# A change to a kernel

A Trainium2 kernel in Tile. Each change is traced through the code before it is run; then its result is given, and at the end why.

## The inputs

From the reference program:

~~~python
D_MODEL = 1024
BATCH = 1
SEQ = 1024
DEPTH = 1
DEC_BATCH = 8
DEC_SEQ = 4
PAST_LEN = 8192
PAGE_SIZE = 128
A_HEADS = 8
A_DK = 128
A_DV = D_MODEL // A_HEADS
A_WIDTH_K = A_HEADS * A_DK
A_WIDTH = A_HEADS * A_DV
A_CHUNK = 64
B_HEADS = 16
B_KV_HEADS = 2
B_GROUP = B_HEADS // B_KV_HEADS
B_HD = 64
B_WIDTH = B_HEADS * B_HD
B_KV_WIDTH = B_KV_HEADS * B_HD
WINDOW = 128
REL_BUCKETS = 32
REL_MAX_DIST = 128
PLE_DIM = 256
EPS = 1e-6
IN_SPLITS = (A_WIDTH_K, A_WIDTH_K, A_WIDTH, A_WIDTH, A_WIDTH,
             B_WIDTH, B_KV_WIDTH, B_KV_WIDTH, B_WIDTH, D_MODEL, D_MODEL)
IN_TOTAL = 2 * A_WIDTH_K + 3 * A_WIDTH + 2 * B_WIDTH + 2 * B_KV_WIDTH + 2 * D_MODEL
kernel_name = 'hgrn2_swa_sink_gated_parallel_decoder_step'
_drawn_inputs = setup_inputs
def setup_inputs(seed: int = 0) -> dict:
    key = jax.random.key(seed)
    ks = jax.random.split(key, 20)
    f32 = jnp.float32
    def nrm(k, shape, s):
        return jax.random.normal(k, shape, f32) * s
    return {
        'x_prompt': nrm(ks[0], (BATCH, SEQ, D_MODEL), 1.0),
        'x_sample': nrm(ks[1], (DEC_BATCH, DEC_SEQ, D_MODEL), 1.0),
        'state_hgrn': nrm(ks[2], (DEPTH, DEC_BATCH, A_HEADS, A_DK, A_DV), 0.5),
        'cache_swa_k': nrm(ks[3], (DEPTH, DEC_BATCH, WINDOW, B_KV_HEADS, B_HD), 1.0),
        'cache_swa_v': nrm(ks[4], (DEPTH, DEC_BATCH, WINDOW, B_KV_HEADS, B_HD), 1.0),
        'p_prompt': nrm(ks[5], (DEPTH, BATCH, SEQ, PLE_DIM), 1.0),
        'p_sample': nrm(ks[6], (DEPTH, DEC_BATCH, DEC_SEQ, PLE_DIM), 1.0),
        'norm_pre': 1.0 + nrm(ks[7], (DEPTH, D_MODEL), 0.05),
        'w_in': nrm(ks[8], (DEPTH, D_MODEL, IN_TOTAL), D_MODEL ** -0.5),
        'hgrn_lb': nrm(ks[9], (DEPTH + 1, A_WIDTH_K), 0.5),
        'hgrn_norm': 1.0 + nrm(ks[10], (DEPTH, A_WIDTH), 0.05),
        'attn_sink': nrm(ks[11], (DEPTH, B_HEADS), 0.5),
        'rel_bias': nrm(ks[12], (REL_BUCKETS, B_HEADS), 0.5),
        'w_pa': nrm(ks[13], (DEPTH, A_WIDTH, D_MODEL), A_WIDTH ** -0.5),
        'w_pb': nrm(ks[14], (DEPTH, B_WIDTH, D_MODEL), B_WIDTH ** -0.5),
        'w_o': nrm(ks[15], (DEPTH, D_MODEL, D_MODEL), D_MODEL ** -0.5),
        'norm_post': 1.0 + nrm(ks[16], (DEPTH, D_MODEL), 0.05),
        'w_ple': nrm(ks[17], (DEPTH, PLE_DIM, D_MODEL), PLE_DIM ** -0.5),
        'w_ple_gate': nrm(ks[18], (DEPTH, D_MODEL, D_MODEL), D_MODEL ** -0.5),
    }
def setup_inputs(seed=0):
    import zlib
    import numpy as np
    out = dict(_drawn_inputs(seed))
    spreads = {}
    factors = {'attn_sink': 8.0}
    for name, (base, spread) in spreads.items():
        noise = np.random.default_rng([zlib.crc32(name.encode()), seed]).standard_normal(out[name].shape)
        drawn = base * np.exp(spread * noise) if base else spread * noise
        out[name] = jnp.asarray(drawn.astype(out[name].dtype))
    for name, factor in factors.items():
        out[name] = (out[name] * factor).astype(out[name].dtype)
    return out
~~~

## The kernel

This version passes the check below. Parts that the changes do not touch are left out, as marked.

~~~python
import math
import numpy as np
import concourse.bass as bass
import concourse.tile as tile
from concourse import mybir
from concourse._compat import with_exitstack
from contextlib import ExitStack
F32 = mybir.dt.float32
F32R = mybir.dt.float32r
BF16 = mybir.dt.bfloat16
I32 = mybir.dt.int32
AF = mybir.ActivationFunctionType
ALU = mybir.AluOpType
PSUM = bass.MemoryType.PSUM
DRAM = bass.MemoryType.DRAM
P = 128
D = 1024
KT = 8
NTOK = 1056
NP = 1024
CH = 352
CHUNKS = ((0, 352), (352, 704), (704, 1056))
FIRST_CHUNKS = ((0, 256), (256, 512), (512, 768), (768, 1056))
NH = 8
NC = 8
EPS = 1e-6
NEG = -1.0e30
O_AQ, O_AF, O_AI, O_AOG, O_AZ = 0, 1024, 2048, 3072, 4096
O_BQ, O_BK, O_BV, O_BZ, O_GA, O_GB = 5120, 6144, 6272, 6400, 7424, 8448
C_ID = 0
C_MA = 128
C_MB = 208
C_M16 = 256
C_SEL = 272
C_VM = 336
C_SM = 344
C_W = C_SM + 2 * 160
def _buckets():
    n = np.arange(128)
    nf = np.maximum(n, 1).astype(np.float32)
    large = 16 + (np.log(nf / np.float32(16)) / np.float32(math.log(8.0)) * np.float32(16)).astype(np.int32)
    return np.where(n < 16, n, np.minimum(large, 31))
def _constants():
    c = np.zeros((P, C_W), np.float32)
# ... lines 45 to 70 left out
    for j in range(383):
        r = j - 127
        e[b[r] if 0 <= r < 128 else 32, j] = 1.0
    e4 = np.zeros((P, 160), np.float32)
    for tt in range(4):
# ... lines 76 to 79 left out
        for s in range(32):
            r = tt - s % 4
            if r >= 0:
                e4[tt * 32 + b[r], 128 + s] = 1.0
    return c, e, e4
@with_exitstack
def tile_decoder_step(ctx: ExitStack, tc: tile.TileContext, x_prompt, x_sample, state_hgrn, cache_k, cache_v,
                      p_prompt, p_sample, norm_pre, w_in, hgrn_lb, hgrn_norm, attn_sink, rel_bias, w_pa, w_pb,
                      w_o, norm_post, w_ple, w_ple_gate, cst_d, e_d, e4_d,
                      y_prompt, y_sample, st_prompt, st_sample, ok_prompt, ov_prompt, ok_sample, ov_sample):
    nc = tc.nc
    V, S, G, T, DM = nc.vector, nc.scalar, nc.gpsimd, nc.tensor, nc.sync
    ctx.enter_context(tc.manual_schedule(engines={mybir.EngineType.PE}))
    def opened(name, bufs=1, space=None, side="left"):
        es = ExitStack()
        kw = {"side": side} if space is None else {"space": space}
        return es.enter_context(tc.tile_pool(name=name, bufs=bufs, reuse_waits="tile", **kw)), es
    cp = ctx.enter_context(tc.tile_pool(name="cp", bufs=1))
    wp = ctx.enter_context(tc.tile_pool(name="wp", bufs=2))
    ep = ctx.enter_context(tc.tile_pool(name="ep", bufs=2))
    dp = ctx.enter_context(tc.tile_pool(name="dp", bufs=1, space=DRAM))
    psg = ctx.enter_context(tc.tile_pool(name="psg", bufs=3, space=PSUM))
    oa_d = [dp.tile([P, NTOK], F32, name=f"oa_d{h}") for h in range(NH)]
    ma_d = [dp.tile([P, NTOK], F32, name=f"ma_d{h}") for h in range(KT)]
    gb_d = [dp.tile([P, NTOK], F32, name=f"gb_d{h}") for h in range(KT)]
    rel_d = dp.tile([16, 384], F32, name="rel_d")
    cst = cp.tile([P, C_W], F32, name="cst")
    ident = cst[:, C_ID:C_ID + P]
    vec = cp.tile([P, 40], F32, name="vec")
    lbt = cp.tile([P, 4, NH], F32, name="lbt")
    sink = cp.tile([P, 16], F32, name="sink")
    ones = cp.tile([P, P], F32, name="ones")
    ssq = cp.tile([P, 9], F32, name="ssq")
    g_post, g_hgrn, g_pre = vec[:, 16:24], vec[:, 24:32], vec[:, 32:40]
    def rsqrt(dst_i, src, scale, tag, pool_):
        n = dst_i.shape[-1]
        a = pool_.tile([P, 16], F32, name=f"rs_a_{tag}", tag="rs_a")[:, :n]
        t = pool_.tile([P, 16], F32, name=f"rs_t_{tag}", tag="rs_t")[:, :n]
        V.tensor_scalar(a, src, scale, EPS, op0=ALU.mult, op1=ALU.add)
        V.tensor_scalar(dst_i, a.bitcast(I32), 1, None, op0=ALU.logical_shift_right)
        V.tensor_scalar(dst_i, dst_i, -1.0, float(0x5F3759DF), op0=ALU.mult, op1=ALU.add)
        y = dst_i.bitcast(F32)
        for _ in range(3):
            V.tensor_tensor(t, y, y, op=ALU.mult)
            V.scalar_tensor_tensor(t, t, -0.5, a, op0=ALU.mult, op1=ALU.mult)
            V.scalar_tensor_tensor(y, t, 1.5, y, op0=ALU.add, op1=ALU.mult)
        return y
    queues = [[], []]
    def enqueue(gen, delay=1, q=0):
        queues[q].append([gen, delay])
    def advance(item):
        d = item[1]
        if callable(d):
            if not d():
                return True
        else:
            item[1] = d - 1
            if item[1] > 0:
                return True
        try:
            item[1] = next(item[0]) or 1
        except StopIteration:
            return False
        return True
    def tick():
        for q in queues:
            if q and not advance(q[0]):
                q.pop(0)
    def drain():
        while any(queues):
            tick()
    wn = [0]
    def weights(srcs, kt=KT, low=None):
        i = wn[0]
        wn[0] += 1
        raw = wp.tile([P, NTOK], F32, name=f"raw{i}", tag="raw")
        raw3 = raw[:, :kt * P].rearrange("p (k m) -> p k m", k=kt)
        for dst, src in srcs:
            DM.dma_start(dst(raw3), src)
        wh = wp.tile([P, KT, P], F32R, name=f"wh{i}", tag="wh")
        wl = wp.tile([P, KT, P], F32R, name=f"wl{i}", tag="wl")
        S.copy(wh[:, :kt, :], raw3)
        (low or V).tensor_tensor(wl[:, :kt, :], raw3, wh[:, :kt, :], op=ALU.subtract)
        return wh, wl
    def w_cols(src, col, kt=KT, low=None):
        return weights([(lambda r: r, src[:, col:col + P].rearrange("(k p) m -> p k m", p=P))], kt, low)
    def w_strips(src, base, c):
        out = []
        for j in range(2):
            col = base + (c + 8 * j) * 64
            out.append((lambda r, j=j: r[:, :, 64 * j:64 * j + 64], src[:, col:col + 64].rearrange("(k p) m -> p k m", p=P)))
        return weights(out)
    def w_rows(i):
        return weights([(lambda r, j=j: r[64 * j:64 * j + 64],
                         w_pb[0, 512 * j:512 * j + 512, i * P:(i + 1) * P].rearrange("(k p) m -> p k m", p=64)) for j in range(2)])
    gn = [0]
    def gemm(w, xh, xl, epilogue, kt=KT, chunks=CHUNKS, quantum=8):
        wh, wl = w
        n = 0
        for lo, hi in chunks:
            gn[0] += 1
            ps = psg.tile([P, 512], F32, name=f"g{gn[0]}", tag="g")[:, :hi - lo]
            sl = slice(lo, hi)
            for k in range(kt):
                for m, (a, b) in enumerate(((wh, xh), (wh, xl), (wl, xh))):
                    T.matmul(ps, a[:, k, :], b(k)[:, sl], start=k == 0 and m == 0, stop=k == kt - 1 and m == 2)
                    n += 1
                    if n % quantum == 0 and not (k == kt - 1 and m == 2):
                        tick()
            epilogue(lo, sl, ps)
            tick()
    def rows(t):
        return lambda k: t[:, k, :]
    ap_, ap_es = opened("ap")
    uHt = ap_.tile([P, KT, NTOK], F32R, name="uH", tag="AH")
    uLt = ap_.tile([P, KT, NTOK], F32R, name="uL", tag="AL")
    uH, uL = rows(uHt), rows(uLt)
    st, st_es = opened("st")
    sps, sps_es = opened("stps", bufs=5, space=PSUM)
    raws = st.tile([40, P], F32, name="raws", bufs=1)
    rs_i = st.tile([P, 9], I32, name="rs_i", bufs=1)
    xts = []
    def load_x(i):
        r = P if i < 8 else 32
        xt = st.tile([P, D], F32, name=f"xt{i}", tag="xt", bufs=7)
        DM.dma_start(xt[:r], x_prompt[0, i * P:(i + 1) * P, :] if i < 8 else x_sample.rearrange("b t d -> (b t) d"))
        xts.append((xt, r))
    V.memset(ssq, 0.0)
    V.memset(ones, 1.0)
    S.dma_start(cst[:, :P], cst_d[:, :P])
    S.dma_start(raws[32:40], norm_pre.rearrange("l (h p) -> (l h) p", p=P))
    S.activation(ones[:, 0:1], ones[:, 0:1], AF.Square)
    load_x(0)
    load_x(1)
    first_w = [w_cols(w_in[0], O_AF, low=G)]
    G.dma_start(raws[0:16], hgrn_lb.rearrange("l (h p) -> (l h) p", p=P))
    G.dma_start(raws[16:24], norm_post.rearrange("l (h p) -> (l h) p", p=P))
    G.dma_start(raws[24:32], hgrn_norm.rearrange("l (h p) -> (l h) p", p=P))
    load_x(2)
    load_x(3)
    first_w.append(w_cols(w_in[0], O_AQ, low=G))
    for i in range(4, 9):
        load_x(i)
    DM.dma_start(cst[:, P:], cst_d[:, P:])
    DM.dma_start(sink, attn_sink.broadcast_to([P, 16]))
    def squares(i):
        xt, r = xts[i]
        sq = st.tile([P, D], BF16, name=f"sq{i}", tag="sq")
        S.activation(sq[:r], xt[:r], AF.Square, accum_out=ssq[:r, i:i + 1])
    def scales(i, n):
        y = rsqrt(rs_i[:, i:i + n], ssq[:, i:i + n], 1.0 / D, f"u{i}", st)
        for j in range(n):
            xt, r = xts[i + j]
            (V if i < 2 else G).tensor_scalar(xt[:r], xt[:r], y[:r, j:j + 1], None, op0=ALU.mult)
    def turn(p, q):
        pt = sps.tile([P, 2, 256], F32, name=f"xp{p}_{q}", tag="xp")
        for k in range(2):
            for j in range(2):
                T.transpose(pt[:, k, j * P:(j + 1) * P], xts[2 * p + j][0][:, (2 * q + k) * P:(2 * q + k + 1) * P], ident)
        dst = slice(256 * p, 256 * p + 256)
        for k in range(2):
            g = g_pre[:, 2 * q + k:2 * q + k + 1]
            S.activation(uHt[:, 2 * q + k, dst], pt[:, k, :], AF.Copy, scale=g)
            V.scalar_tensor_tensor(uLt[:, 2 * q + k, dst], pt[:, k, :], g, uHt[:, 2 * q + k, dst], op0=ALU.mult, op1=ALU.subtract)
    def turn_last():
        pt = sps.tile([P, 8, 32], F32, name="xp8", tag="xp")
        for k in range(KT):
            T.transpose(pt[:, k, :], xts[8][0][:32, k * P:(k + 1) * P], ident[:32, :32])
        ut = st.tile([P, 8, 32], F32, name="ut8", bufs=1)
        dst = slice(NP, NTOK)
        V.tensor_tensor(ut, pt, g_pre[:, :, None].broadcast_to([P, 8, 32]), op=ALU.mult)
        S.copy(uHt[:, :, dst], ut)
        V.tensor_tensor(uLt[:, :, dst], ut, uHt[:, :, dst], op=ALU.subtract)
    def x_rest():
        for p in range(1, 4):
            n = 2 if p < 3 else 3
            for i in range(2 * p, 2 * p + n):
                squares(i)
            scales(2 * p, n)
            for q in range(4):
                yield 1
                turn(p, q)
        turn_last()
    for i in range(2):
        squares(i)
        scales(i, 1)
    pv = sps.tile([P, 512], F32, name="pv", tag="xp")
    T.transpose(pv[:, :40], raws, ident[:40, :40])
    V.tensor_copy(vec, pv[:, :40])
    for q in range(4):
        turn(0, q)
    m = st.tile([P, NH], F32, name="lbm", bufs=1)
    V.tensor_tensor(m, vec[:, 0:8], vec[:, 8:16], op=ALU.max)
    for r in range(2):
        V.tensor_tensor(lbt[:, r, :], vec[:, 8 * r:8 * r + 8], m, op=ALU.subtract)
    S.activation(lbt[:, 0:2, :], lbt[:, 0:2, :], AF.Exp)
    V.tensor_tensor(lbt[:, 2, :], lbt[:, 0, :], lbt[:, 1, :], op=ALU.add)
    V.reciprocal(lbt[:, 2, :], lbt[:, 2, :])
    V.tensor_tensor(lbt[:, 2, :], lbt[:, 2, :], lbt[:, 0, :], op=ALU.mult)
    V.tensor_scalar(lbt[:, 3, :], lbt[:, 2, :], -1.0, 1.0, op0=ALU.mult, op1=ALU.add)
    lb, lb1 = lbt[:, 2, :], lbt[:, 3, :]
    hg = hps = None
    att = None
    ssl = slice(NP, NTOK)
    done = set()
    def until(*keys):
        return lambda: all(k in done for k in keys)
    pn = [0]
    def single(pool_=None, tag="s"):
        pn[0] += 1
        return (pool_ or hps).tile([P, 512], F32, name=f"b{pn[0]}", tag=tag, bufs=1)
    def double():
        pn[0] += 1
        return hps.tile([P, 1024], F32, name=f"d{pn[0]}", tag="d", bufs=2)
    def to_natural(src, dst, copy):
        b = double()
        for i in range(8):
            T.transpose(b[:, i * P:(i + 1) * P], src[:, i * P:(i + 1) * P], ident)
        copy(dst[:, 0:8, :], b.rearrange("p (i v) -> p i v", i=8))
        b = single()
        T.transpose(b[:32, :P], src[:, ssl], ident)
        return b
    def hgrn_proj(h, preloaded=()):
        c0 = h * P
        pre = list(preloaded)
        F = hg.tile([P, NTOK], F32, name=f"F{h}", tag="F")
        K = hg.tile([P, NTOK], F32, name=f"K{h}", tag="K")
        QP = hg.tile([P, 264, 10], F32, name=f"QP{h}", tag="QP")
        F4 = F.rearrange("p (b t) -> p b t", t=4)
        def ep_f(ci, sl, ps):
            S.activation(F[:, sl], ps, AF.Sigmoid)
            V.tensor_scalar(F[:, sl], F[:, sl], lb1[:, h:h + 1], lb[:, h:h + 1], op0=ALU.mult, op1=ALU.add)
            V.tensor_scalar(K[:, sl], F[:, sl], -1.0, 1.0, op0=ALU.mult, op1=ALU.add)
        def ep_q(ci, sl, ps):
            n = ps.shape[-1]
            sq = hg.tile([P, 512], F32, name=f"sq{h}_{ci}", tag="sz", bufs=2)[:, :n]
            S.activation(sq, ps, AF.Sigmoid)
            s4, p4 = (a.rearrange("p (b t) -> p b t", t=4) for a in (sq, ps))
            o = QP[:, ci // 4:(ci + n) // 4, :]
            V.tensor_tensor(o[:, :, 0:3], p4[:, :, 1:4], s4[:, :, 1:4], op=ALU.mult)
            V.tensor_tensor(o[:, :, 6:7], p4[:, :, 0:1], s4[:, :, 0:1], op=ALU.mult)
        if pre:
            wf, wq = pre
            for ch in FIRST_CHUNKS:
                gemm(wf, uH, uL, ep_f, chunks=(ch,))
                gemm(wq, uH, uL, ep_q, chunks=(ch,))
        else:
            gemm(w_cols(w_in[0], O_AF + c0), uH, uL, ep_f)
            gemm(w_cols(w_in[0], O_AQ + c0), uH, uL, ep_q)
        V.tensor_tensor(QP[:, :, 7:8], QP[:, :, 0:1], F4[:, :, 1:2], op=ALU.mult)
        V.tensor_tensor(QP[:, :, 3:5], QP[:, :, 1:3], F4[:, :, 2:4], op=ALU.mult)
        V.tensor_tensor(QP[:, :, 8:9], QP[:, :, 3:4], F4[:, :, 1:2], op=ALU.mult)
        V.tensor_tensor(QP[:, :, 5:6], QP[:, :, 4:5], F4[:, :, 2:3], op=ALU.mult)
        V.tensor_tensor(QP[:, :, 9:10], QP[:, :, 5:6], F4[:, :, 1:2], op=ALU.mult)
        vn = hg.tile([P, 9, P], F32, name=f"vn{h}", tag="vn")
        Gt = hg.tile([P, NTOK], F32, name=f"G{h}", tag="G")
        enqueue(hgrn_chain(h, F4, QP, K, vn, Gt), 2)
        vT = hg.tile([P, 2640], F32, name=f"vT{h}", tag="QP")[:, :NTOK]
        def ep_v(ci, sl, ps):
            S.copy(vT[:, sl], ps)
        def turn_v():
            b = to_natural(vT, vn, S.copy)
            S.copy(vn[:32, 8, :], b[:32, :P])
            done.add(("v", h))
            yield 1
        def ep_og(ci, sl, ps):
            S.activation(Gt[:, sl], ps, AF.Sigmoid)
        def ep_z(ci, sl, ps):
            sz = hg.tile([P, 512], F32, name=f"sz{h}_{ci}", tag="sz", bufs=2)[:, :CH]
            S.activation(sz, ps, AF.Sigmoid)
            V.scalar_tensor_tensor(sz, ps, g_hgrn[:, h:h + 1], sz, op0=ALU.mult, op1=ALU.mult)
            G.tensor_tensor(Gt[:, sl], Gt[:, sl], sz, op=ALU.mult)
        yield
        gemm(w_cols(w_in[0], O_AI + c0), uH, uL, ep_v)
        enqueue(turn_v(), 2, q=1)
        gemm(w_cols(w_in[0], O_AOG + c0), uH, uL, ep_og)
        gemm(w_cols(w_in[0], O_AZ + c0), uH, uL, ep_z)
        done.add(("z", h))
    def halves(ap, hh):
        v = ap.rearrange("p (b two h) -> p b two h", two=2, h=hh)
        return v[:, :, 0, :], v[:, :, 1, :]
    def hgrn_chain(h, F4, QP, K, vn, Gt):
        QE = hg.tile([P, NTOK], F32, name=f"QE{h}", tag="QE")
        RB = hg.tile([P, 64, 24], F32, name=f"RB{h}", tag="RB")
        Tb = hg.tile([P, 1056], F32, name=f"Tb{h}", tag="Tb")
        attD = hg.tile([P, NC, 32], F32, name=f"attD{h}", tag="attD")
        attS = hg.tile([32, 32], F32, name=f"attS{h}", tag="attS")
        S0 = hg.tile([P, 8, P], F32, name=f"S0{h}", tag="S0")
# ... lines 368 to 380 left out
        V.tensor_tensor(R3[:, :, 5, :], R3[:, :, 4, :], T44[:, :, 1:2].broadcast_to([P, 64, 4]), op=ALU.mult)
        yield 3
        bA = double()
        bB = double()
        for c in range(NC):
            for a in range(4):
                s0 = c * P + 32 * a
                T.matmul(bA[32 * a:32 * a + 32, P * c:P * c + 80], K[:, s0:s0 + 32], QP[:, s0 // 4:s0 // 4 + 8, :].rearrange("p b j -> p (b j)"),
                         start=True, stop=True, tile_position=(0, 32 * a))
        T.matmul(bB[:32, 384:464], K[:, ssl], QP[:, 256:264, :].rearrange("p b j -> p (b j)"), start=True, stop=True, tile_position=(0, 0))
        mA = cst[:, C_MA:C_MA + 80].rearrange("p (b j) -> p b j", j=10)
        bA4 = bA.rearrange("p (c x) -> p c x", c=NC)[:, :, 0:80].rearrange("p c (b j) -> p c b j", j=10)
# ... lines 393 to 397 left out
        for n, (lo, hi, t0) in enumerate(((6, 10, 0), (0, 3, 1), (3, 5, 2), (5, 6, 3))):
            mk = mA[:, :, lo:hi]
            if n == 0:
                V.tensor_tensor(aD4, bA4[:, :, :, lo:hi], mk[:, None].broadcast_to([P, NC, 8, hi - lo]), op=ALU.mult)
                V.tensor_tensor(aS3, bS3[:, :, lo:hi], mk[:32], op=ALU.mult)
            else:
                V.copy_predicated(aD4[:, :, :, t0:], mk.bitcast(I32)[:, None].broadcast_to([P, NC, 8, hi - lo]), bA4[:, :, :, lo:hi])
                V.copy_predicated(aS3[:, :, t0:], mk[:32].bitcast(I32), bS3[:, :, lo:hi])
# ... lines 406 to 408 left out
        V.tensor_tensor(T16, T8[:, :, 0], T8[:, :, 1], op=ALU.mult)
        for j, src in ((1, Q16[:, :, 1, :]), (2, R3[:, :, 3, :]), (3, R3[:, :, 5, :])):
            V.tensor_tensor(Q16[:, :, j, :], src, T44[:, :, 0:1].broadcast_to([P, 64, 4]), op=ALU.mult)
        yield 5
        for c in range(NC):
            for a in range(4):
                s0 = c * P + 32 * a
                T.matmul(bB[32 * a:32 * a + 32, 48 * c:48 * c + 48], K[:, s0:s0 + 32], RB[:, s0 // 16:s0 // 16 + 2, :].rearrange("p b j -> p (b j)"),
                         start=True, stop=True, tile_position=(0, 32 * a))
        K16 = K[:, :NP].rearrange("p (b j t) -> p b j t", j=4, t=4)
        V.tensor_tensor(K16[:, :, 0::2, :], K16[:, :, 0::2, :], T44[:, :, 1::2, None].broadcast_to([P, 64, 2, 4]), op=ALU.mult)
# ... lines 420 to 428 left out
        for hh in (16, 32, 64):
# ... lines 430 to 455 left out
            if hh == 16:
                m16 = cst[:, C_M16:C_M16 + 16].bitcast(I32)[:, None, :].broadcast_to([P, NC, 16])
                V.copy_predicated(attD[:, :, 16:32], m16, bB[:, 512:640].rearrange("p (c t) -> p c t", c=NC))
                for a in range(4):
                    r = slice(32 * a, 32 * a + 32)
                    S.copy(att[r, :, r], attD[r])
            elif hh == 32:
                for a in (0, 2):
                    S.copy(att[32 * a:32 * a + 32, :, 32 * a + 32:32 * a + 64],
                           bB[32 * a:32 * a + 32, 640:896].rearrange("p (c t) -> p c t", c=NC))
            else:
                S.copy(att[:64, :, 64:128], bD[:64].rearrange("p (c t) -> p c t", c=NC))
            yield 2
        TC = cur
        kn = hg.tile([P, 9, P], F32, name=f"kn{h}", tag="kn")
        kS = hg.tile([96, P], F32R, name=f"kS{h}", tag="kS")
        b = to_natural(K, kn, S.copy)
        S.copy(kS[0:32], b[:32, :P])
        V.tensor_tensor(kS[32:64], b[:32, :P], kS[0:32], op=ALU.subtract)
        V.tensor_copy(kS[64:96], b[:32, :P])
        yield 2
        while ("v", h) not in done:
            yield 1
        St = hg.tile([P, NC, P], F32, name=f"St{h}", tag="St")
        b = double()
        for c in range(NC):
            T.matmul(b[:, c * P:(c + 1) * P], kn[:, c, :], vn[:, c, :], start=True, stop=True)
        V.tensor_copy(St[:, 0, :], b[:, :P])
        for c in range(1, NC):
            V.scalar_tensor_tensor(St[:, c, :], St[:, c - 1, :], TC[:, c:c + 1], b[:, c * P:(c + 1) * P], op0=ALU.mult, op1=ALU.add)
        DM.dma_start(st_prompt[0, 0, h], St[:, NC - 1, :])
        vS = hg.tile([96, 8, P], F32R, name=f"vS{h}", tag="vS")
        vh = hg.tile([32, 2, P], F32R, name=f"vh{h}", tag="vh")
        S.copy(vh[:, 0, :], vn[:32, 8, :])
        V.tensor_tensor(vh[:, 1, :], vn[:32, 8, :], vh[:, 0, :], op=ALU.subtract)
        mV = cst[:32, C_VM:C_VM + 8][:, :, None].broadcast_to([32, 8, P])
        for i, part in enumerate((0, 0, 1)):
            G.tensor_tensor(vS[32 * i:32 * i + 32], vh[:, part:part + 1, :].broadcast_to([32, 8, P]), mV, op=ALU.mult)
        oi = hg.tile([P, 2, P], F32, name=f"oi{h}", tag="oi")
        b = single()
        for g in range(2):
            for bl in range(4):
                T.matmul(b[32 * bl:32 * bl + 32, g * P:(g + 1) * P], QE[:, ssl], S0[:, 4 * g + bl, :], start=True, stop=True,
                         tile_position=(0, 32 * bl))
        S.copy(oi, b[:, :256].rearrange("p (g v) -> p g v", g=2))
        yield 3
        ssh = hg.tile([P, 9], F32, name=f"ssh{h}", tag="ssh")
        V.memset(ssh, 1.0)
        junk = hg.tile([P, P], F32, name=f"junk{h}", tag="junk")
        bO = double()
        for c in range(NC):
            o = bO[:, c * P:(c + 1) * P]
            T.matmul(o, att[:, c, :], vn[:, c, :], start=True, stop=c == 0)
            if c > 0:
                T.matmul(o, QE[:, c * P:(c + 1) * P], St[:, c - 1, :], start=False, stop=True)
        for c in range(NC):
            S.activation(junk, bO[:, c * P:(c + 1) * P], AF.Square, accum_out=ssh[:, c:c + 1])
        bs = single()
        T.matmul(bs[:32, :P], attS, vn[:32, 8, :], start=True, stop=False, tile_position=(0, 0))
        for g in range(2):
            T.matmul(bs[:32, :P], cst[:, C_SEL + 32 * g:C_SEL + 32 * g + 32], oi[:, g, :], start=False, stop=g == 1, tile_position=(0, 0))
        S.activation(junk[:32], bs[:32, :P], AF.Square, accum_out=ssh[:32, 8:9])
        ri = hg.tile([P, 9], I32, name=f"ri{h}", tag="ri")
        y = rsqrt(ri, ssh, 1.0 / P, f"h{h}", hg)
        on = hg.tile([P, 9, P], F32, name=f"on{h}", tag="kn")
        for c in range(NC):
            S.activation(on[:, c, :], bO[:, c * P:(c + 1) * P], AF.Copy, scale=y[:, c:c + 1])
        S.activation(on[:32, 8, :], bs[:32, :P], AF.Copy, scale=y[:32, 8:9])
        yield 2
        b = double()
        for g in range(2):
            T.matmul(b[:, 512 * g:512 * g + 512], kS, vS[:, 4 * g:4 * g + 4, :], start=True, stop=True)
        for i in range(8):
            V.scalar_tensor_tensor(S0[:, i, :], S0[:, i, :], T4[:, 256 + i:257 + i], b[:, i * P:(i + 1) * P], op0=ALU.mult, op1=ALU.add)
        DM.dma_start(st_sample[0, :, h].rearrange("b d v -> d b v"), S0)
        yield 4
        while ("z", h) not in done:
            yield 1
        b = double()
        for c in range(NC):
# ... lines 536 to 542 left out
    hg, hg_es = opened("hg", side="right")
    att = hg.tile([P, NC, P], F32, name="att")
    G.memset(att, 0.0)
    for h in range(NH):
        proj = hgrn_proj(h, first_w if h == 0 else ())
        next(proj)
        if h == 0:
            assert len(queues[0]) == 1
            sps_es.close()
            st_es.close()
            hps, hps_es = opened("hps", space=PSUM)
        for _ in proj:
            pass
    kv, kv_es = opened("kv")
    KK = [kv.tile([P, NP], F32R, name=f"KK{j}") for j in range(2)]
    KL = [kv.tile([P, NP], F32R, name=f"KL{j}") for j in range(2)]
    KTs = kv.tile([P, 32], F32, name="KTs")
    vN = kv.tile([P, 9, P], F32, name="vN")
    for j in range(2):
        V.memset(KL[j][64 - 64 * j:128 - 64 * j].bitcast(F32), 0.0)
    kt = ep.tile([P, NTOK], F32, name="kt", tag="ep")
    vt = ep.tile([P, NTOK], F32, name="vt", tag="ep")
    def ep_k(ci, sl, ps):
        n = min(sl.stop, NP) - sl.start
        d = slice(sl.start, sl.start + n)
        S.copy(kt[:, sl], ps)
        for j in range(2):
            r = slice(64 * j, 64 * j + 64)
            o = slice(64 - 64 * j, 128 - 64 * j)
            S.copy(KK[j][r, d], kt[r, d])
            V.tensor_copy(KK[j][o, d], kt[r, d])
            V.tensor_tensor(KL[j][r, d], kt[r, d], KK[j][r, d], op=ALU.subtract)
        if sl.stop == NTOK:
            V.tensor_copy(KTs, kt[:, ssl])
    def ep_bv(ci, sl, ps):
        S.copy(vt[:, sl], ps)
    def turn_kv():
        setup = hg.tile([P, 64 * 24], F32, name="setup", tag="RB")
# ... lines 581 to 583 left out
        DM.dma_start(rb[:32], rel_bias)
        yield 1
        b = single()
        T.transpose(b[:, :P], kt[:, NP - P:NP], ident)
        T.transpose(b[:32, P:2 * P], kt[:, ssl], ident)
        ko = hg.tile([P, 2, P], F32, name="ko", tag="oi")
        S.copy(ko[:, 0, :], b[:, :P])
        S.copy(ko[:32, 1, :], b[:32, P:2 * P])
        DM.dma_start(ok_prompt[0, 0].rearrange("s k d -> s (k d)"), ko[:, 0, :])
        for i in range(8):
            DM.dma_start(ok_sample[0, i, 124:128].rearrange("s k d -> s (k d)"), ko[4 * i:4 * i + 4, 1, :])
        yield 3
        b = single()
        T.matmul(b[:16, :384], rb, e33, start=True, stop=True)
        V.tensor_copy(rel, b[:16, :384])
        DM.dma_start(rel_d, rel)
        yield until("vt")
        b = to_natural(vt, vN, S.copy)
        S.copy(vN[:32, 8, :], b[:32, :P])
        DM.dma_start(ov_prompt[0, 0].rearrange("s k d -> s (k d)"), vN[:, 7, :])
        for i in range(8):
            DM.dma_start(ov_sample[0, i, 124:128].rearrange("s k d -> s (k d)"), vN[4 * i:4 * i + 4, 8, :])
    gemm(w_cols(w_in[0], O_BK), uH, uL, ep_k)
    enqueue(turn_kv(), 2)
    gemm(w_cols(w_in[0], O_BV), uH, uL, ep_bv)
    done.add("vt")
    DM.dma_start(ok_sample[0, :, 0:124].rearrange("b s k d -> b (s k d)"), cache_k[0, :, 4:128].rearrange("b s k d -> b (s k d)"))
    DM.dma_start(ov_sample[0, :, 0:124].rearrange("b s k d -> b (s k d)"), cache_v[0, :, 4:128].rearrange("b s k d -> b (s k d)"))
    drain()
    hps_es.close()
    hg_es.close()
    oap, oap_es = opened("oa", side="right")
    oHs, oLs = [], []
    for h in range(NH):
        t = oap.tile([P, NTOK], F32, name=f"oar{h}", tag="oar", bufs=2)
        oHs.append(oap.tile([P, NTOK], F32R, name=f"oH{h}"))
        oLs.append(oap.tile([P, NTOK], F32R, name=f"oL{h}"))
        DM.dma_start(t, oa_d[h])
        S.copy(oHs[h], t)
        V.tensor_tensor(oLs[h], t, oHs[h], op=ALU.subtract)
    sgs = {}
    def gate_a(i):
        sg = ep.tile([P, NTOK], F32, name=f"sga{i}", tag="ep")
        sgs[i] = sg
        def ep_ga(ci, sl, ps):
            S.activation(sg[:, sl], ps, AF.Sigmoid)
        gemm(w_cols(w_in[0], O_GA + i * P), uH, uL, ep_ga)
    gate_a(0)
    for i in range(KT):
        if i + 1 < KT:
            gate_a(i + 1)
        def ep_pa(ci, sl, ps):
            V.tensor_tensor(sgs[i][:, sl], sgs[i][:, sl], ps, op=ALU.mult)
        gemm(w_cols(w_pa[0], i * P), lambda k: oHs[k], lambda k: oLs[k], ep_pa)
        DM.dma_start(ma_d[i], sgs[i])
    oap_es.close()
    obp, obp_es = opened("ob", side="right")
    o32 = [obp.tile([P, NTOK], F32, name=f"o32_{c}") for c in range(KT)]
    aw, aw_es = opened("aw", side="right")
    aps, aps_es = opened("aps", space=PSUM)
    qS = aw.tile([P, 8, 4, 8], F32, name="qS")
    zS = aw.tile([P, 8, 32], F32, name="zS")
    def attention(c, stk, zt):
        hank = aw.tile([P, 2, 256], F32, name=f"hank{c}", tag="hank")
        for j in range(2):
            src = rel_d[c + 8 * j:c + 8 * j + 1, 0:256]
            DM.dma_start(hank[:, j, :], bass.AP(src.tensor, src.offset, [[1, P], [1, 256]]))
        lgs, mxs = [], []
        def logits(hf, half):
            lg, mx = lgs[hf], mxs[hf]
            for j in range(2):
                b = aps.tile([P, 512], F32, name=f"lp{c}_{hf}_{half}_{j}", tag="lg", bufs=2)
# ... lines 656 to 683 left out
        for hf in range(2):
            lgs.append(aw.tile([P, 2, 4, 256], F32, name=f"lg{c}_{hf}", tag="lg", bufs=2))
            mxs.append(aw.tile([P, 4, 8], F32, name=f"mx{c}_{hf}", tag="mx", bufs=2))
# ... lines 687 to 692 left out
        def turn(hf, kb, qs):
            n = len(qs)
            b = aps.tile([P, 512], F32, name=f"pt{c}_{hf}_{kb}", tag="pt", bufs=2)
            for j in range(2):
                for w, q in enumerate(qs):
                    half = 128 if q == kb else 0
                    T.transpose(b[:, 256 * j + P * w:256 * j + P * w + P], lgs[hf][:, j, q - 4 * hf, half:half + P], ident)
            pT = aw.tile([P, 2, 256], F32, name=f"pT{c}_{hf}_{kb}", tag="pT", bufs=3)
            src = b.rearrange("p (j q) -> p j q", j=2)[:, :, :n * P]
            if kb % 2:
                S.copy(pT[:, :, :n * P], src)
            else:
                V.tensor_copy(pT[:, :, :n * P], src)
            return pT
# ... lines 707 to 709 left out
        for n in range(len(items) + 2):
            if n < len(items):
                pend.append((turn(*items[n]), *items[n]))
            if n >= 2:
                pT, hf, kb, qs = pend.pop(0)
                first, last = n in (2, 6), n in (5, 10)
                if first:
                    po = aps.tile([P, 512], F32, name=f"po{c}_{hf}", tag="po")
# ... lines 718 to 730 left out
    def sample_attention():
        relw = aw.tile([P, 2, P], F32, name="relw", tag="stk0", bufs=2)
        t_ = aw.tile([P, NP], F32, name="sx", tag="stk1", bufs=2)
# ... lines 734 to 744 left out
        cK = aw.tile([P, 2, 8, P], F32, name="cK", tag="lg", bufs=2)
        cVt = aw.tile([P, 2, 8, P], F32, name="cV", tag="lg", bufs=2)
# ... lines 747 to 751 left out
        for g in range(2):
            b = aps.tile([P, 512], F32, name=f"ckp{g}", tag="pt", bufs=2)
# ... lines 754 to 756 left out
        for j in range(2):
            b = aps.tile([P, 512], F32, name=f"rsp{j}", tag="lg", bufs=2)
# ... lines 759 to 762 left out
        for j in range(2):
            r = slice(64 * j, 64 * j + 64)
            b = aps.tile([P, 512], F32, name=f"slp{j}", tag="lg", bufs=2)
# ... lines 766 to 786 left out
        pSc = aw.tile([P, 4, P], F32, name="pSc", tag="pT", bufs=3)
        pSn = aw.tile([P, 4, P], F32, name="pSn", tag="pT", bufs=3)
        b = aps.tile([P, 512], F32, name="psc", tag="pt", bufs=2)
        b2 = aps.tile([P, 512], F32, name="psn", tag="pt", bufs=2)
# ... lines 791 to 796 left out
        po = aps.tile([P, 512], F32, name="spo", tag="po")
# ... lines 798 to 807 left out
    for c in range(KT):
        stk = [aw.tile([P, NP], F32R, name=f"stk{c}_{j}", tag=f"stk{j}", bufs=2) for j in range(2)]
        def ep_bq(ci, sl, ps):
            n = min(sl.stop, NP) - sl.start
            d = slice(sl.start, sl.start + n)
            for j in range(2):
                r = slice(64 * j, 64 * j + 64)
                o = slice(64 - 64 * j, 128 - 64 * j)
                S.activation(stk[j][r, d], ps[r, :n], AF.Copy, scale=0.125)
                V.scalar_tensor_tensor(stk[j][o, d], ps[r, :n], 0.125, stk[j][r, d], op0=ALU.mult, op1=ALU.subtract)
            if sl.stop == NTOK:
                S.activation(qS[:, :, :, c], ps[:, n:].rearrange("p (b t) -> p b t", b=8), AF.Copy, scale=0.125)
        gemm(w_strips(w_in[0], O_BQ, c), uH, uL, ep_bq, quantum=6)
        drain()
        zt = aw.tile([P, NTOK], F32, name=f"zt{c}", tag="zt")
        def ep_bz(ci, sl, ps):
            S.activation(zt[:, sl], ps, AF.Tanh, scale=0.5)
            V.scalar_tensor_tensor(zt[:, sl], zt[:, sl], 1.0, ps, op0=ALU.add, op1=ALU.mult)
            if sl.stop == NTOK:
                V.tensor_copy(zS[:, c, :], zt[:, ssl])
        enqueue(attention(c, stk, zt), 1)
        gemm(w_strips(w_in[0], O_BZ, c), uH, uL, ep_bz, quantum=6)
        done.add(("bz", c))
    def gate_b(i):
        sg = ep.tile([P, NTOK], F32, name=f"sgb{i}", tag="ep")
        def ep_gb(ci, sl, ps):
            S.activation(sg[:, sl], ps, AF.Tanh, scale=0.5)
            V.tensor_scalar(sg[:, sl], sg[:, sl], 0.5, 0.5, op0=ALU.mult, op1=ALU.add)
        gemm(w_cols(w_in[0], O_GB + i * P), uH, uL, ep_gb)
        DM.dma_start(gb_d[i], sg)
# ... lines 838 to 846 left out
    for c in range(KT):
        obH.append(obs.tile([P, NTOK], F32R, name=f"obH{c}"))
        obL.append(obs.tile([P, NTOK], F32R, name=f"obL{c}"))
        S.copy(obH[c], o32[c])
        V.tensor_tensor(obL[c], o32[c], obH[c], op=ALU.subtract)
    for i in range(5, KT):
        gate_b(i)
    mHt = ap_.tile([P, KT, NTOK], F32R, name="mH", tag="AH")
    mLt = ap_.tile([P, KT, NTOK], F32R, name="mL", tag="AL")
    mH, mL = rows(mHt), rows(mLt)
    for i in range(KT):
        gbt = ep.tile([P, NTOK], F32, name=f"gbr{i}", tag="ep")
        mat = ep.tile([P, NTOK], F32, name=f"mar{i}", tag="ep")
        DM.dma_start(gbt, gb_d[i])
        DM.dma_start(mat, ma_d[i])
        def ep_pb(ci, sl, ps):
            V.tensor_tensor(gbt[:, sl], gbt[:, sl], ps, op=ALU.mult)
            V.tensor_tensor(gbt[:, sl], gbt[:, sl], mat[:, sl], op=ALU.add)
            S.copy(mHt[:, i, sl], gbt[:, sl])
            V.tensor_tensor(mLt[:, i, sl], gbt[:, sl], mHt[:, i, sl], op=ALU.subtract)
# ... lines 867 to 869 left out
    yp, _ = opened("yp", side="right")
    ctx.enter_context(_)
    fps, _ = opened("fps", space=PSUM)
    ctx.enter_context(_)
    yT = [yp.tile([P, NTOK], F32, name=f"yT{i}") for i in range(KT)]
    acc = yp.tile([P, NTOK], F32, name="acc")
    pH = yp.tile([P, 2, NTOK], F32R, name="pH")
    pL = yp.tile([P, 2, NTOK], F32R, name="pL")
    def turn_p():
        for i in range(9):
            r = P if i < 8 else 32
            pt = yp.tile([P, 256], F32, name=f"pp{i}", tag="pp", bufs=2)
            DM.dma_start(pt[:r], p_prompt[0, 0, i * P:(i + 1) * P, :] if i < 8 else p_sample[0].rearrange("b t d -> (b t) d"))
            yield 3
            b = fps.tile([P, 512], F32, name=f"ppp{i}", tag="xp", bufs=3)
# ... lines 885 to 891 left out
    for i in range(KT):
        def ep_y(ci, sl, ps):
            S.activation(yT[i][:, sl], ps, AF.Copy, scale=g_post[:, i:i + 1])
            if i == 0:
                S.activation(acc[:, sl], ps, AF.Square)
            else:
                sq = ep.tile([P, NTOK], F32, name=f"ysq{i}_{ci}", tag="ep")
                S.activation(sq[:, :CH], ps, AF.Square)
                V.tensor_tensor(acc[:, sl], acc[:, sl], sq[:, :CH], op=ALU.add)
# ... lines 901 to 903 left out
    xp, _ = opened("x1", side="right")
    ctx.enter_context(_)
    x1H = [xp.tile([P, NTOK], F32R, name=f"x1H{i}") for i in range(KT)]
    x1L = [xp.tile([P, NTOK], F32R, name=f"x1L{i}") for i in range(KT)]
    fp, _ = opened("fp")
    ctx.enter_context(_)
    eT = [fp.tile([P, NTOK], F32, name=f"eT{i}") for i in range(KT)]
    def residual():
        xcs = {}
        def load(i):
            xc = fp.tile([P, 9, P], F32, name=f"xc{i}", tag="xc", bufs=2)
            DM.dma_start(xc[:, 0:8, :], x_prompt[0, :, i * P:(i + 1) * P].rearrange("(n p) c -> p n c", p=P))
            DM.dma_start(xc[:32, 8, :], x_sample.rearrange("b t d -> (b t) d")[:, i * P:(i + 1) * P])
            xcs[i] = xc
        for i in range(2):
            load(i)
        b = fps.tile([P, 512], F32, name="sqp", tag="sm", bufs=2)
# ... lines 921 to 926 left out
        ri = fp.tile([P, 9], I32, name="rip")
# ... lines 928 to 930 left out
        for i in range(9):
            r = P if i < 8 else 32
            dgs.append(fp.tile([P, P], F32, name=f"dg{i}", tag="dg", bufs=5))
# ... lines 934 to 937 left out
            if i >= 4:
                for q in (range(5) if i == 4 else (i,)):
                    if q % 4 == 0:
                        bs.append(fps.tile([P, 512], F32, name=f"rbp{q}", tag="sm", bufs=2))
# ... lines 942 to 948 left out
        for i in range(KT):
# ... lines 950 to 953 left out
            for hf in range(3):
                n, r = (4, P) if hf < 2 else (1, 32)
                b = fps.tile([P, 512], F32, name=f"xtp{i}_{hf}", tag="xp", bufs=3)
# ... lines 957 to 970 left out
        def ep_e(ci, sl, ps):
            S.copy(eT[i][:, sl], ps)
        gemm(w_cols(w_ple[0], i * P, 2), rows(pH), rows(pL), ep_e, kt=2, quantum=6)
    drain()
    def turn_out(i):
        on = fp.tile([P, 9, P], F32, name=f"out{i}", tag="xc", bufs=2)
        for hf in range(3):
            n, r = (4, P) if hf < 2 else (1, 32)
            b = fps.tile([P, 512], F32, name=f"op{i}_{hf}", tag="xp", bufs=3)
# ... lines 980 to 989 left out
    for i in range(KT):
        def ep_o(ci, sl, ps):
            sg = ep.tile([P, NTOK], F32, name=f"sgo{i}_{ci}", tag="ep")
            S.activation(sg[:, :CH], ps, AF.Sigmoid)
            V.tensor_tensor(eT[i][:, sl], eT[i][:, sl], sg[:, :CH], op=ALU.mult)
            V.tensor_tensor(yT[i][:, sl], yT[i][:, sl], eT[i][:, sl], op=ALU.add)
# ... lines 996 to 998 left out
_INS = ["x_prompt", "x_sample", "state_hgrn", "cache_swa_k", "cache_swa_v", "p_prompt", "p_sample", "norm_pre", "w_in", "hgrn_lb",
        "hgrn_norm", "attn_sink", "rel_bias", "w_pa", "w_pb", "w_o", "norm_post", "w_ple", "w_ple_gate"]
_OUTS = [(1, 1024, 1024), (8, 4, 1024), (1, 1, 8, 128, 128), (1, 8, 8, 128, 128), (1, 1, 128, 2, 64), (1, 1, 128, 2, 64),
         (1, 8, 128, 2, 64), (1, 8, 128, 2, 64)]
def kernel(**inputs):
# ... lines 1004 to 1010 left out
    for name, a in named:
        arrays[f"in_{name}_dram"] = a
        args.append(nc.dram_tensor(f"in_{name}_dram", a.shape, mybir.dt.from_np(a.dtype), kind="ExternalInput").ap())
    for i, shape in enumerate(_OUTS):
        args.append(nc.dram_tensor(f"out_{i}_dram", shape, F32, kind="ExternalOutput").ap())
# ... lines 1016 to 1020 left out
~~~

## The check

Each version is built for the chip and then run in the instruction-level simulator with its race detector on. The run must end, and the outputs must be finite and agree with the reference within bounds. A version can fail by a data race, a semaphore race, a deadlock, NaN or inf, wrong values, a read of memory that it has not written, or a refusal by the build. The simulator fills memory that was never written with NaN and refuses most reads of bytes that still belong to an earlier tile. Tile gives a tile its slot at its first write; tiles of one tag take their slots in the order in which the code first writes them, while other ready work may be reordered; a deadlock over slots is found when the kernel is built.

## Change 1, to the kernel above

~~~diff
--- before.py
+++ after.py
@@ -20,6 +20,8 @@
 NP = 1024
 CH = 352
 CHUNKS = ((0, 352), (352, 704), (704, 1056))
+X_WAIT = (3, 1, 1)
+X_WAIT2 = (2, 2)
 FIRST_CHUNKS = ((0, 256), (256, 512), (512, 768), (768, 1056))
 NH = 8
 NC = 8
@@ -111,19 +113,28 @@
     ones = cp.tile([P, P], F32, name="ones")
     ssq = cp.tile([P, 9], F32, name="ssq")
     g_post, g_hgrn, g_pre = vec[:, 16:24], vec[:, 24:32], vec[:, 32:40]
-    def rsqrt(dst_i, src, scale, tag, pool_):
+    def rsqrt_steps(dst_i, src, scale, tag, pool_):
         n = dst_i.shape[-1]
         a = pool_.tile([P, 16], F32, name=f"rs_a_{tag}", tag="rs_a")[:, :n]
         t = pool_.tile([P, 16], F32, name=f"rs_t_{tag}", tag="rs_t")[:, :n]
+        y = dst_i.bitcast(F32)
         V.tensor_scalar(a, src, scale, EPS, op0=ALU.mult, op1=ALU.add)
+        yield
         V.tensor_scalar(dst_i, a.bitcast(I32), 1, None, op0=ALU.logical_shift_right)
+        yield
         V.tensor_scalar(dst_i, dst_i, -1.0, float(0x5F3759DF), op0=ALU.mult, op1=ALU.add)
-        y = dst_i.bitcast(F32)
+        yield
         for _ in range(3):
             V.tensor_tensor(t, y, y, op=ALU.mult)
+            yield
             V.scalar_tensor_tensor(t, t, -0.5, a, op0=ALU.mult, op1=ALU.mult)
+            yield
             V.scalar_tensor_tensor(y, t, 1.5, y, op0=ALU.add, op1=ALU.mult)
-        return y
+            yield
+    def rsqrt(dst_i, src, scale, tag, pool_):
+        for _ in rsqrt_steps(dst_i, src, scale, tag, pool_):
+            pass
+        return dst_i.bitcast(F32)
     queues = [[], []]
     def enqueue(gen, delay=1, q=0):
         queues[q].append([gen, delay])
@@ -149,7 +160,7 @@
         while any(queues):
             tick()
     wn = [0]
-    def weights(srcs, kt=KT, low=None):
+    def weights(srcs, kt=KT, split=True):
         i = wn[0]
         wn[0] += 1
         raw = wp.tile([P, NTOK], F32, name=f"raw{i}", tag="raw")
@@ -158,11 +169,13 @@
             DM.dma_start(dst(raw3), src)
         wh = wp.tile([P, KT, P], F32R, name=f"wh{i}", tag="wh")
         wl = wp.tile([P, KT, P], F32R, name=f"wl{i}", tag="wl")
+        if not split:
+            return wh, wl, raw3
         S.copy(wh[:, :kt, :], raw3)
-        (low or V).tensor_tensor(wl[:, :kt, :], raw3, wh[:, :kt, :], op=ALU.subtract)
+        V.tensor_tensor(wl[:, :kt, :], raw3, wh[:, :kt, :], op=ALU.subtract)
         return wh, wl
-    def w_cols(src, col, kt=KT, low=None):
-        return weights([(lambda r: r, src[:, col:col + P].rearrange("(k p) m -> p k m", p=P))], kt, low)
+    def w_cols(src, col, kt=KT, split=True):
+        return weights([(lambda r: r, src[:, col:col + P].rearrange("(k p) m -> p k m", p=P))], kt, split)
     def w_strips(src, base, c):
         out = []
         for j in range(2):
@@ -204,34 +217,42 @@
         xt = st.tile([P, D], F32, name=f"xt{i}", tag="xt", bufs=7)
         DM.dma_start(xt[:r], x_prompt[0, i * P:(i + 1) * P, :] if i < 8 else x_sample.rearrange("b t d -> (b t) d"))
         xts.append((xt, r))
+    first = ExitStack()
+    first.enter_context(tc.manual_schedule(engines={mybir.EngineType.Activation, mybir.EngineType.DVE, mybir.EngineType.Pool}))
+    V.memset(ones, 1.0)
     V.memset(ssq, 0.0)
-    V.memset(ones, 1.0)
     S.dma_start(cst[:, :P], cst_d[:, :P])
+    S.dma_start(raws[0:16], hgrn_lb.rearrange("l (h p) -> (l h) p", p=P))
     S.dma_start(raws[32:40], norm_pre.rearrange("l (h p) -> (l h) p", p=P))
-    S.activation(ones[:, 0:1], ones[:, 0:1], AF.Square)
+    S.dma_start(raws[16:24], norm_post.rearrange("l (h p) -> (l h) p", p=P))
+    S.dma_start(raws[24:32], hgrn_norm.rearrange("l (h p) -> (l h) p", p=P))
+    S.activation(ssq[:, 8:9], ones[:, 0:1], AF.Exp)
     load_x(0)
     load_x(1)
-    first_w = [w_cols(w_in[0], O_AF, low=G)]
-    G.dma_start(raws[0:16], hgrn_lb.rearrange("l (h p) -> (l h) p", p=P))
-    G.dma_start(raws[16:24], norm_post.rearrange("l (h p) -> (l h) p", p=P))
-    G.dma_start(raws[24:32], hgrn_norm.rearrange("l (h p) -> (l h) p", p=P))
-    load_x(2)
-    load_x(3)
-    first_w.append(w_cols(w_in[0], O_AQ, low=G))
-    for i in range(4, 9):
+    first_w = [w_cols(w_in[0], c, split=False) for c in (O_AF, O_AQ)]
+    for i in range(2, 9):
         load_x(i)
     DM.dma_start(cst[:, P:], cst_d[:, P:])
     DM.dma_start(sink, attn_sink.broadcast_to([P, 16]))
+    def split_w(i):
+        wh, wl, raw3 = first_w[i]
+        S.copy(wh, raw3)
+        G.tensor_tensor(wl, raw3, wh, op=ALU.subtract)
     def squares(i):
         xt, r = xts[i]
         sq = st.tile([P, D], BF16, name=f"sq{i}", tag="sq")
         S.activation(sq[:r], xt[:r], AF.Square, accum_out=ssq[:r, i:i + 1])
-    def scales(i, n):
-        y = rsqrt(rs_i[:, i:i + n], ssq[:, i:i + n], 1.0 / D, f"u{i}", st)
-        for j in range(n):
-            xt, r = xts[i + j]
-            (V if i < 2 else G).tensor_scalar(xt[:r], xt[:r], y[:r, j:j + 1], None, op0=ALU.mult)
-    def turn(p, q):
+    def chain(i, n):
+        return rsqrt_steps(rs_i[:, i:i + n], ssq[:, i:i + n], 1.0 / D, f"u{i}", st)
+    def run(gen, n=16):
+        for _ in range(n):
+            if next(gen, 0) == 0:
+                break
+    def scale(i, hf):
+        xt, r = xts[i]
+        c = slice(512 * hf, 512 * hf + 512)
+        V.tensor_scalar(xt[:r, c], xt[:r, c], rs_i.bitcast(F32)[:r, i:i + 1], None, op0=ALU.mult)
+    def turn(p, q, beside=()):
         pt = sps.tile([P, 2, 256], F32, name=f"xp{p}_{q}", tag="xp")
         for k in range(2):
             for j in range(2):
@@ -240,6 +261,8 @@
         for k in range(2):
             g = g_pre[:, 2 * q + k:2 * q + k + 1]
             S.activation(uHt[:, 2 * q + k, dst], pt[:, k, :], AF.Copy, scale=g)
+            if beside:
+                run(beside, 2)
             V.scalar_tensor_tensor(uLt[:, 2 * q + k, dst], pt[:, k, :], g, uHt[:, 2 * q + k, dst], op0=ALU.mult, op1=ALU.subtract)
     def turn_last():
         pt = sps.tile([P, 8, 32], F32, name="xp8", tag="xp")
@@ -251,30 +274,59 @@
         S.copy(uHt[:, :, dst], ut)
         V.tensor_tensor(uLt[:, :, dst], ut, uHt[:, :, dst], op=ALU.subtract)
     def x_rest():
+        squares(2)
+        yield 1
+        squares(3)
+        yield 1
+        nxt = chain(2, 2)
         for p in range(1, 4):
-            n = 2 if p < 3 else 3
-            for i in range(2 * p, 2 * p + n):
-                squares(i)
-            scales(2 * p, n)
+            run(nxt)
+            yield 1
+            if p < 3:
+                n = 2 if p < 2 else 3
+                for i in range(2 * p + 2, 2 * p + 2 + n):
+                    squares(i)
+                    yield 1
+                nxt = chain(2 * p + 2, n)
+            for hf in range(2):
+                for i in range(2 * p, 2 * p + (2 if p < 3 else 3)):
+                    scale(i, hf)
+            yield X_WAIT[p - 1]
             for q in range(4):
+                turn(p, q, nxt if p < 3 else ())
                 yield 1
-                turn(p, q)
+            if p < 3:
+                yield X_WAIT2[p - 1]
         turn_last()
-    for i in range(2):
-        squares(i)
-        scales(i, 1)
+    squares(0)
     pv = sps.tile([P, 512], F32, name="pv", tag="xp")
     T.transpose(pv[:, :40], raws, ident[:40, :40])
     V.tensor_copy(vec, pv[:, :40])
-    for q in range(4):
-        turn(0, q)
     m = st.tile([P, NH], F32, name="lbm", bufs=1)
     V.tensor_tensor(m, vec[:, 0:8], vec[:, 8:16], op=ALU.max)
     for r in range(2):
         V.tensor_tensor(lbt[:, r, :], vec[:, 8 * r:8 * r + 8], m, op=ALU.subtract)
     S.activation(lbt[:, 0:2, :], lbt[:, 0:2, :], AF.Exp)
+    squares(1)
+    S.activation(ssq[:, 8:9], ones[:, 0:1], AF.Sigmoid)
+    ch0, ch1 = chain(0, 1), chain(1, 1)
+    run(ch0, 9)
+    for _ in range(3):
+        run(ch1, 1)
+        run(ch0, 1)
+    run(ch0)
+    split_w(0)
+    split_w(1)
+    scale(0, 0)
+    run(ch1, 3)
+    scale(0, 1)
+    run(ch1)
+    scale(1, 0)
+    scale(1, 1)
     V.tensor_tensor(lbt[:, 2, :], lbt[:, 0, :], lbt[:, 1, :], op=ALU.add)
     V.reciprocal(lbt[:, 2, :], lbt[:, 2, :])
+    for q in range(4):
+        turn(0, q)
     V.tensor_tensor(lbt[:, 2, :], lbt[:, 2, :], lbt[:, 0, :], op=ALU.mult)
     V.tensor_scalar(lbt[:, 3, :], lbt[:, 2, :], -1.0, 1.0, op0=ALU.mult, op1=ALU.add)
     lb, lb1 = lbt[:, 2, :], lbt[:, 3, :]
@@ -321,8 +373,8 @@
         if pre:
             wf, wq = pre
             for ch in FIRST_CHUNKS:
-                gemm(wf, uH, uL, ep_f, chunks=(ch,))
-                gemm(wq, uH, uL, ep_q, chunks=(ch,))
+                gemm(wf[:2], uH, uL, ep_f, chunks=(ch,), quantum=4)
+                gemm(wq[:2], uH, uL, ep_q, chunks=(ch,), quantum=4)
         else:
             gemm(w_cols(w_in[0], O_AF + c0), uH, uL, ep_f)
             gemm(w_cols(w_in[0], O_AQ + c0), uH, uL, ep_q)
@@ -547,6 +599,7 @@
         proj = hgrn_proj(h, first_w if h == 0 else ())
         next(proj)
         if h == 0:
+            first.close()
             assert len(queues[0]) == 1
             sps_es.close()
             st_es.close()
~~~

### Trace

1. The diff, in order.
   - `X_WAIT`, `X_WAIT2`: delay constants.
   - `rsqrt` becomes the generator `rsqrt_steps` plus a wrapper; tags `rs_a`, `rs_t`.
   - `weights`/`w_cols`: `low` becomes `split`; tags `raw`, `wh`, `wl`.
   - `first` puts Activation, DVE and Pool under `manual_schedule`.
   - Loads of `raws` move to the ACT queue; two dummy activations write `ssq[:, 8:9]`.
   - `split_w`, `chain`, `run` and `scale` are new, and `turn` gains `beside`.
   - `x_rest` is re-paced.
   - The opening sequence interleaves `ch0` and `ch1`.
   - The first gemms use `wf[:2]` and `quantum=4`.
   - `first.close()` comes before the pools are closed.

2. Delays and `x_rest`. Is each column of `uH`/`uL` written before its gemm reads it? The enqueue line is not among the printed lines, so a start delay of 1 is assumed. A gemm has 24 matmuls. With quantum 4 it ticks at 4, 8, 12, 16 and 20 and once after the epilogue, which is 6, so each chunk pair has 12 ticks.
   - Ticks 1 and 2: `squares(2)`, `squares(3)`. Tick 3: chain(2,2). Ticks 4 and 5: squares 4 and 5. Tick 6: scales, then a wait of 3.
   - Ticks 9 to 12: `turn(1,0..3)`. Chunk 256:512 begins after tick 12.
   - Tick 13 yields 2. Tick 15: `run(nxt)`. Ticks 16 to 18: squares 6 to 8. Tick 19: scales. Ticks 20 to 23: `turn(2,0..3)`. Chunk 512:768 begins after tick 24.
   - Tick 24 yields 2. Tick 26: run. Tick 27: scales. Ticks 28 to 31: `turn(3,0..3)`. Tick 32: `turn_last` and the end. The last chunk begins after tick 36.
   
   A delay of 2 would put `turn(1,3)` (k = 6, 7) after the fourth matmul of the chunk, still before k = 6. The generator is popped before tick 48, so `assert len(queues[0]) == 1` sees only `hgrn_chain`.

3. `weights` with `split=False`. Who writes `wh` and `wl`? `split_w(i)` does `S.copy(wh, raw3)` and the Pool subtract, for i = 0 and 1, both before the gemms in code order. All operands are SBUF, which Pool may access. `wf[:2]` removes `raw3`. The `raw` and `wh` tags have 2 slots and only tiles 0 and 1 are live here, so no third tile is written first.

4. Loads of `raws`. Rows 0:16, 16:24, 24:32 and 32:40 are all written before `T.transpose(pv[:, :40], raws, ...)`, and `ident` comes from `cst[:, :P]`. Moving them to the ACT queue leaves the tracked dependence in place. The writes cover 40 rows.

5. `ssq[:, 8:9]`. The dummy Exp and Sigmoid leave about 2.72 and then 0.73 there in all 128 rows. `squares(8)` writes rows 0:32 later, and only `xt[:32]` is scaled with column 8. Rows 32 to 127 stay finite through the chain. Does an accumulator output add to its old content? The Trainium skill ("ScalarE activation tables: per-element evaluation and per-set limits") describes summing the results along the free dim into the engine's accumulator, and says nothing of the destination's old bytes. Even if they were added, 0.73/1024 against a mean near 1 is tiny.

6. `xt`, 7 slots for 9 tiles. `xt7` waits for the transposes of `xt0` in `turn(0,q)`. Those need `ident`, the scales and `vec`, none of which waits for `xt7`. The sync loads queued behind it are xt8, the rest of `cst`, and `sink`; the masks are not used by `turn(0,q)`. This ring closes without a cycle.

7. PSUM tag `xp`: 5 banks for `sps` and 3 for `psg` make 8. `pv` is first, its copy to `vec` is adjacent, and each turn is evacuated directly after its transposes. No read of an older `xp` tile follows a sixth first write.

8. `rs_a` and `rs_t`. How many slots do they have? `opened(name, bufs=1, ...)` makes `st` with `opened("st")`, and `pool_.tile([P, 16], F32, name=f"rs_a_{tag}", tag="rs_a")` gives no `bufs`. So there is one slot per tag. The old `rsqrt` ran each chain to its end, so the next `a` came after the last read of the previous one.

9. The interleaving by hand. One chain has 3 + 3·3 = 12 DVE instructions: number 1 writes `a`, 2 shifts, 3 subtracts, and 4–6, 7–9 and 10–12 are the Newton rounds. The middle instruction of each round (5, 8, 11) reads `a`.
   - `run(ch0, 9)` issues ch0 1 to 9. Tile `rs_a_u0` holds the only slot.
   - First trip of `for _ in range(3)`: `run(ch1, 1)` calls `tile()` and issues ch1 1, which is the first write of `rs_a_u1`; then ch0 10.
   - Middle trip: ch1 2, then ch0 11: `V.scalar_tensor_tensor(t, t, -0.5, a, ...)`, a read of `rs_a_u0`.
   - Last trip: ch1 3, then ch0 12.
   
   `rs_t_u1` is first written by ch1 4, in `run(ch1, 3)`, after ch0 has ended, so `rs_t` is free of the overlap.

10. Could another order of issue save `rs_a`? The first write of `rs_a_u1` must wait until every accessor of `rs_a_u0` is done, and ch0 11 is one. A free scheduler might place ch0 10 to 12 first. Here `first.enter_context(tc.manual_schedule(engines={... DVE ...}))` is open and closes only after `next(proj)`, so DVE keeps code order. ch1 1 is ahead of ch0 11 on DVE and waits for it; ch0 11 cannot pass. Both are on one in-order queue, so the cycle does not depend on timing.

11. Other chains. In `x_rest`, `nxt` for chain(4,2) starts only inside `turn(1,0)`, after `run(nxt)` finished chain(2,2). Four turns with two `run(beside, 2)` each allow 16 steps for 12 instructions. Chain(6,3) likewise starts after chain(4,2) was run out. Only `ch0` and `ch1` overlap.

12. Remaining places. `G.memset(att, 0.0)` follows the Pool subtracts in manual order and waits for nothing later. The first epilogues on ACT and DVE follow code order with one-way dependences. `scale` writes columns 0:512 and 512:1024, the whole of `xt`.

13. Forecast. Pacing, weights, `ssq`, `xt` and PSUM hold. The one fault is the single `rs_a` slot wanted by ch1 while ch0 still has a read ahead of it on an in-order DVE. It is certain on every schedule, and slot cycles are found when the kernel is built. A deadlock is expected first.

Verdict before the run: it deadlocks (chance of passing: 5 in 100).

### Result

The version deadlocked.

~~~text
DeadlockException: Deadlock detected!
Tile ssh1_1935 (needed by I-1936, InstMemset from kernel.py::555) is waiting for a slot of tag 'ssh' of pool 'hg' (bufs=1); all of that tag's slots are held by ssh0_1156.
Tile rs_a_u1_177 (needed by I-179, InstTensorScalarPtr from kernel.py::121) is waiting for a slot of tag 'rs_a' of pool 'st' (bufs=1); all of that tag's slots are held by rs_a_u0_166.
Tile xt7_147 (needed by I-148, InstDMACopy from kernel.py::218) is waiting for a slot of tag 'xt' of pool 'st' (bufs=7); all of that tag's slots are held by xt0_125, xt1_127, xt2_137, xt3_139, xt4_141, xt5_143, xt6_145.
Tile wh2_685 (needed by I-687, InstTensorCopy from kernel.py::174) is waiting for a slot of tag 'wh' of pool 'wp' (bufs=2); all of that tag's slots are held by wh0_131, wh1_135.
Tile raw4_1038 (needed by I-1039, InstDMACopy from kernel.py::169) is waiting for a slot of tag 'raw' of pool 'wp' (bufs=2); all of that tag's slots are held by raw2_683, raw3_830.
Tile S01_1490 (needed by I-1491, InstDMACopy from kernel.py::420) is waiting for a slot of tag 'S0' of pool 'hg' (bufs=1); all of that tag's slots are held by S00_711.
If the tiles on a line above must be live at the same time, raise bufs= for their tag or give some of them another tag.
  line 1069, in kernel: with _tile.TileContext(nc) as tc:
~~~

## Trying a fix

Steps 8 to 10 found it: `rs_a_u1_177`, first written by I-179, waits for the one `rs_a` slot of `st`, held by `rs_a_u0_166`, which ch0's eleventh instruction still reads. A repair must give both live chains storage; disjoint columns of one tile do.

~~~diff
--- before.py
+++ after.py
@@ -114,7 +114,8 @@
     ssq = cp.tile([P, 9], F32, name="ssq")
     g_post, g_hgrn, g_pre = vec[:, 16:24], vec[:, 24:32], vec[:, 32:40]
-    def rsqrt_steps(dst_i, src, scale, tag, pool_):
+    def rsqrt_steps(dst_i, src, scale, tag, pool_, a=None):
         n = dst_i.shape[-1]
-        a = pool_.tile([P, 16], F32, name=f"rs_a_{tag}", tag="rs_a")[:, :n]
+        if a is None:
+            a = pool_.tile([P, 16], F32, name=f"rs_a_{tag}", tag="rs_a")[:, :n]
         t = pool_.tile([P, 16], F32, name=f"rs_t_{tag}", tag="rs_t")[:, :n]
         y = dst_i.bitcast(F32)
@@ -212,4 +213,5 @@
     raws = st.tile([40, P], F32, name="raws", bufs=1)
     rs_i = st.tile([P, 9], I32, name="rs_i", bufs=1)
+    rs_av = st.tile([P, 16], F32, name="rs_av", bufs=1)
     xts = []
     def load_x(i):
@@ -244,5 +246,5 @@
         S.activation(sq[:r], xt[:r], AF.Square, accum_out=ssq[:r, i:i + 1])
     def chain(i, n):
-        return rsqrt_steps(rs_i[:, i:i + n], ssq[:, i:i + n], 1.0 / D, f"u{i}", st)
+        return rsqrt_steps(rs_i[:, i:i + n], ssq[:, i:i + n], 1.0 / D, f"u{i}", st, rs_av[:, i:i + n])
     def run(gen, n=16):
         for _ in range(n):
~~~

The five chains use columns 0, 1, 2:4, 4:6 and 6:9 of one 16-column tile, so ch1 takes no new slot while ch0 reads its own column. `rs_av` replaces the equally sized `rs_a` slot in `st`, so the space total stays. `rs_t` keeps one slot, since ch1's fourth instruction follows ch0's end. The left-out enqueue line could still hide a pacing fault, a smaller risk. Chance of passing: 85 in 100.

The patched version passed the check.

The pass confirms that separate columns of `rs_av` cure the fault; the patched version was not run on a chip. The patch keeps ch0 and ch1 interleaved and gives up no part of the change. Storage for both chains was not the only possible repair: issuing ch0 11 before ch1 1 would also break the cycle, at the cost of most of the interleaving. `rs_t` stays at one slot, which suffices for the printed interleaving but would fail in the same way if `run(ch1, 1)` were lengthened so that ch1 4 came before ch0 ended.

## Why change 1 failed

The rule follows from what the check section states of Tile: a tile takes its slot at its first write, and with one slot per tag that write waits for the last use of the tile before it. Under `manual_schedule` DVE keeps code order, so a last use placed behind the write cannot go first. Before the change `rsqrt` ran each chain to its end before the next tile's first write.

On a chip. The build stops while the instructions are being ordered, so no program exists and nothing reaches a chip.

The trace in hindsight. The forecast of a deadlock was right, and by the real cause: steps 8 to 10 decided it and hold. Step 2 rested on a guess, since the enqueue of `x_rest` is not printed and its delay was assumed. The patched version leaves the pacing, the split weights, `ssq[:, 8:9]`, the seven `xt` slots and the `xp` banks of steps 2 to 7 unchanged, and its pass shows that none of them fails in the simulator; it does not confirm the assumed delay. Step 11 is tested only in part: `rs_t` still has one slot, but the chains no longer compete for `rs_a`. That no other chains overlap rests on the printed code.

To carry over. When a helper that ran to its end becomes a generator and two of its runs are interleaved on an engine kept in code order, count the slots of each tag it allocates. Where the tiles live at once outnumber the slots, check that no use of the tile whose slot is wanted stands behind the later tile's first write.
